# A change to a kernel

A Trainium2 kernel in Tile. Each change is traced through the code before it is run; then its result is given, and at the end why.

## The inputs

From the reference program:

~~~python
D_MODEL = 2048
BATCH = 1
SEQ = 256
DEPTH = 1
DEC_BATCH = 8
DEC_SEQ = 16
PAST_LEN = 128
CHUNK = 64
D_POOL = D_MODEL
POOL_WINDOWS = (2, 4, 8, 16)
N_POOL_GROUPS = len(POOL_WINDOWS)
POOL_GROUP = D_POOL // N_POOL_GROUPS
POOL_KEEP = max(POOL_WINDOWS) - 1
D_INNER = 2 * D_MODEL
SSD_HEAD_DIM = 64
SSD_HEADS = D_INNER // SSD_HEAD_DIM
SSD_GROUPS = 8
HEADS_PER_GROUP = SSD_HEADS // SSD_GROUPS
D_STATE = 128
CONV_W = 4
D_CONV = D_INNER + 2 * SSD_GROUPS * D_STATE
SSD_CHUNK = CHUNK
NORM_GROUP = D_INNER // SSD_GROUPS
D_FF = 4 * D_MODEL
N_BRANCH = 2
OFF_POOL = 0
OFF_Z = OFF_POOL + D_POOL
OFF_XBC = OFF_Z + D_INNER
OFF_DT = OFF_XBC + D_CONV
OFF_GATE = OFF_DT + SSD_HEADS
IN_COLS = OFF_GATE + N_BRANCH * D_MODEL
EPS = 1e-6
kernel_name = 'hybrid_pool_ssd_stream_step'
_drawn_inputs = setup_inputs
def setup_inputs(seed: int = 0) -> dict:
    key = jax.random.key(seed)
    ks = jax.random.split(key, 24)
    f32 = jnp.float32
    nrm = lambda k, shape, s: jax.random.normal(k, shape, f32) * s
    dt0 = jnp.exp(jax.random.uniform(ks[9], (DEPTH, SSD_HEADS), f32, math.log(1e-3), math.log(1e-1)))
    return {
        'x_prompt': nrm(ks[0], (BATCH, SEQ, D_MODEL), 1.0),
        'x_sample': nrm(ks[1], (DEC_BATCH, DEC_SEQ, D_MODEL), 1.0),
        'state_pool': nrm(ks[2], (DEPTH, DEC_BATCH, POOL_KEEP, D_POOL), 1.0),
        'state_conv': nrm(ks[3], (DEPTH, DEC_BATCH, CONV_W - 1, D_CONV), 1.0),
        'state_ssm': nrm(ks[4], (DEPTH, DEC_BATCH, SSD_HEADS, SSD_HEAD_DIM, D_STATE), 0.1),
        'w_in': nrm(ks[5], (DEPTH, D_MODEL, IN_COLS), D_MODEL ** -0.5),
        'pool_w': nrm(ks[6], (DEPTH, N_POOL_GROUPS, POOL_GROUP, POOL_GROUP), POOL_GROUP ** -0.5),
        'pool_scale': 1.0 + nrm(ks[7], (DEPTH, D_POOL), 0.1),
        'conv_w': nrm(ks[8], (DEPTH, CONV_W, D_CONV), CONV_W ** -0.5),
        'conv_b': nrm(ks[10], (DEPTH, D_CONV), 0.01),
        'dt_bias': dt0 + jnp.log(-jnp.expm1(-dt0)),
        'a_log': jnp.log(jax.random.uniform(ks[11], (DEPTH, SSD_HEADS), f32, 1.0, 16.0)),
        'd_skip': 1.0 + nrm(ks[12], (DEPTH, SSD_HEADS), 0.1),
        'ssd_norm': 1.0 + nrm(ks[13], (DEPTH, D_INNER), 0.1),
        'w_pool_proj': nrm(ks[14], (DEPTH, D_POOL, D_MODEL), D_POOL ** -0.5),
        'w_ssd_proj': nrm(ks[15], (DEPTH, D_INNER, D_MODEL), D_INNER ** -0.5),
        'w_out': nrm(ks[16], (DEPTH, D_MODEL, D_MODEL), D_MODEL ** -0.5),
        'g_mix_pre': 1.0 + nrm(ks[17], (DEPTH, D_MODEL), 0.1),
        'g_mix_post': 1.0 + nrm(ks[18], (DEPTH, D_MODEL), 0.1),
        'w_up': nrm(ks[19], (DEPTH, D_MODEL, D_FF), D_MODEL ** -0.5),
        'w_down': nrm(ks[20], (DEPTH, D_FF, D_MODEL), D_FF ** -0.5),
        'g_mlp_pre': 1.0 + nrm(ks[21], (DEPTH, D_MODEL), 0.1),
        'g_mlp_post': 1.0 + nrm(ks[22], (DEPTH, D_MODEL), 0.1),
    }
def setup_inputs(seed=0):
    import zlib
    import numpy as np
    out = dict(_drawn_inputs(seed))
    spreads = {}
    factors = {'conv_b': 3.425}
    for name, (base, spread) in spreads.items():
        noise = np.random.default_rng([zlib.crc32(name.encode()), seed]).standard_normal(out[name].shape)
        drawn = base * np.exp(spread * noise) if base else spread * noise
        out[name] = __import__('jax').numpy.asarray(drawn.astype(out[name].dtype))
    for name, factor in factors.items():
        out[name] = (out[name] * factor).astype(out[name].dtype)
    return out
~~~

## The kernel

This version passes the check below. Parts that the changes do not touch are left out, as marked.

~~~python
from contextlib import ExitStack, contextmanager, nullcontext
import concourse.bass as bass
import concourse.tile as tile
from concourse import mybir
F32 = mybir.dt.float32
F32R = mybir.dt.float32r
I32 = mybir.dt.int32
AF = mybir.ActivationFunctionType
ALU = mybir.AluOpType
PSUM = bass.MemoryType.PSUM
DRAM = bass.MemoryType.DRAM
P = 128
T = 384
TP = 256
NB = 8
TS_ = 16
DM = 2048
KD = DM // P
G = 8
NH = 64
EPS = 1e-6
WINDOWS = (2, 4, 8, 16)
MAGIC = 1597463007.0
NWARM = 6
C_IDENT, C_ONES, C_MASK, C_CM, C_BM = 0, 128, 256, 768, 1024
C_RC, C_SCAN, C_END = 1032, 1096, 1504
V_GPRE, V_GMLP, V_PSC, V_CW, V_CB, V_NRM, V_DSK, V_DTB, V_ALOG, V_PAR, V_END = 0, 16, 32, 48, 240, 288, 320, 352, 353, 354, 384
def build(ctx, tc, io):
    nc = tc.nc
    v, s, te, gp, sy = nc.vector, nc.scalar, nc.tensor, nc.gpsimd, nc.sync
    consts = ctx.enter_context(tc.tile_pool(name="consts", bufs=1))
    wpool = ctx.enter_context(tc.tile_pool(name="wpool", bufs=3))
    psm = ctx.enter_context(tc.tile_pool(name="psm", bufs=2, space=PSUM))
    pss = ctx.enter_context(tc.tile_pool(name="pss", bufs=6, space=PSUM))
    dram = ctx.enter_context(tc.tile_pool(name="dram", bufs=1, space=DRAM))
    cst = consts.tile([P, C_END], F32, name="cst")
    onesr = consts.tile([P, P], F32R, name="onesr")
    vec = consts.tile([P, V_END], F32, name="vec")
    ident = cst[:, C_IDENT : C_IDENT + P]
    ones = cst[:, C_ONES : C_ONES + P]
    def mmtile(name):
        return psm.tile([P, 512], F32, tag="mm", name=name)
    def sstile(name):
        return pss.tile([P, 512], F32, tag="ss", name=name)
    def behind(ins):
        return nullcontext() if ins is None else tc.issue_after(ins.ins)
    cut = [None, None]
    def wfetch(src, name):
        w = wpool.tile([P, 1024], F32, tag="w", name=f"w_{name}")
        sy.dma_start(w, src)
        return w, name
    def wsplit(f):
        w, name = f
        h = wpool.tile([P, 1024], F32R, tag="wh", name=f"wh_{name}")
        l = wpool.tile([P, 1024], F32R, tag="wl", name=f"wl_{name}")
        cut[0] = s.activation(h, w, AF.Copy)
        cut[1] = v.tensor_tensor(l, w, h.bitcast(F32), ALU.subtract)
        return h, l
    def dve_later():
        return behind(cut[1])
    @contextmanager
    def later():
        with behind(cut[0]), behind(cut[1]):
            yield
    def wload(src, name):
        return wsplit(wfetch(src, name))
    def woven(a):
        return a.rearrange("p (a n) -> p n a", a=2)
    def pairs(a):
        return a.rearrange("p (n a) -> p n a", a=2)
    def even_odd(a):
        return a.rearrange("p (n a) -> p a n", a=2)
    def halves(a):
        return a.rearrange("p (a n) -> p a n", a=2)
    def mm3w(out, wh, wl, xh, xl, first, last):
        return mm3(pairs(out), wh, wl, woven(xh), woven(xl), first, last)
    def mm3(out, wh, wl, xh, xl, first, last, **how):
        te.matmul(out, wh, xh, start=first, stop=False, **how)
        te.matmul(out, wh, xl, start=False, stop=False, **how)
        return te.matmul(out, wl, xh, start=False, stop=last, **how)
    last = [None]
    bank = [mmtile]
    chain = [False]
    def half(o, q, wl_, rhs):
        h, l = wl_
        with behind(last[0] if chain[0] else None):
            for k in range(8):
                i = q * 8 + k
                c = slice(k * P, k * P + P)
                ins = mm3w(o, h[:, c], l[:, c], rhs[i][0], rhs[i][1], i == 0, i == len(rhs) - 1)
        last[0] = ins
    queue, ready = [], []
    def take(src, name):
        if not queue and not ready:
            return wload(src, name)
        while queue and len(ready) < 3:
            ready.append((queue[0][1], wload(*queue.pop(0))))
        got, hl = ready.pop(0)
        assert got == name, (got, name)
        return hl
    steps = []
    def tick():
        for todo in steps:
            todo.pop(0)()
        steps[:] = [todo for todo in steps if todo]
    def proj(units, rhs, name, hook=None):
        o = bank[0](f"pj_{name}")[:, :T]
        for q, src in enumerate(units):
            half(o, q, take(src, f"{name}_{q}"), rhs)
            if hook:
                hook()
            tick()
        return o
    def moving(o, units, lhs, tail, done, pool=None, own=0, hook=None, mid=None, held=None):
        nk = 2 * len(units)
        n = len(units)
        def mm(b, wh, wl, k, k2):
            t = slice(b * P, b * P + P)
            c = slice(k2 * 512, k2 * 512 + 512)
            mh, ml = lhs[k][0][:, t], lhs[k][1][:, t]
            out, vh, vl = pairs(o[b]), woven(wh[:, c]), woven(wl[:, c])
            te.matmul(out, mh, vh, start=k == 0 and b != held, stop=False, skip_group_check=b == held)
            te.matmul(out, mh, vl, start=False, stop=False, skip_group_check=b == held)
            last[0] = te.matmul(out, ml, vh, start=False, stop=k == nk - 1, skip_group_check=b == held)
# ... lines 125 to 133 left out
        for kp in range(n - own, n):
            f, name = wfetch(*units[kp])
            h = pool.tile([P, 1024], F32R, name=f"eh_{name}")
            l = pool.tile([P, 1024], F32R, name=f"el_{name}")
# ... lines 138 to 148 left out
    def three(name):
        return [sstile(f"{name}_{b}") for b in range(3)]
    def newton(y, a, hm):
        v.tensor_scalar(y.bitcast(I32), hm.bitcast(I32), -0.5, MAGIC - 2.0**22 - 2.0**30, ALU.mult, ALU.add)
        for _ in range(3):
            v.tensor_tensor(a, y, y, ALU.mult)
            v.tensor_tensor(a, a, hm, ALU.mult)
            v.scalar_tensor_tensor(out=y, in0=a, scalar=1.5, in1=y, op0=ALU.add, op1=ALU.mult)
        return y
    def norm_bc(pool, sumsq, n, name, after=None):
        h = pool.tile([P, T], F32R, tag="nr", name=f"nh_{name}", bufs=2)
        l = pool.tile([P, T], F32R, tag="nr", name=f"nl_{name}", bufs=2)
# ... lines 161 to 168 left out
        a = pool.tile([P, T], F32, tag="nr", name=f"na_{name}", bufs=2)
        y = pool.tile([P, T], F32, tag="nr", name=f"ny_{name}", bufs=2)
        return newton(y, a, hm)
    a_scr = [dram.tile([P, T], F32, name=f"a_scr{i}") for i in range(32)]
    ma_scr = [dram.tile([P, T], F32, name=f"ma_scr{i}") for i in range(KD)]
    gb_scr = [dram.tile([P, T], F32, name=f"gb_scr{i}") for i in range(KD)]
    t_scr = [dram.tile([T, P], F32, name=f"t_scr{i}") for i in range(40)]
    d_scr = dram.tile([P, NH], F32, name="d_scr")
    cum_scr = dram.tile([NH, T], F32, name="cum_scr")
    dec_scr = dram.tile([NH, NB], F32, name="dec_scr")
    win = io["w_in"]
    def in_units(i):
        return [win[i - 5, 0], win[i - 5, 1]]
    main = ExitStack()
    small = main.enter_context(tc.tile_pool(name="small", bufs=1, side="right"))
    xgp = main.enter_context(tc.tile_pool(name="xgp", bufs=1, side="right"))
    rstd = small.tile([P, T], F32, name="rstd")
    yx = small.tile([P, 56], F32, name="yx")[:, :3]
    xg, xr = [], []
    pha = ExitStack()
    pa = pha.enter_context(tc.tile_pool(name="pha", bufs=2, reuse_waits="tile"))
    warm = pa.tile([P, 512], mybir.dt.bfloat16, name="warm", bufs=1)
    XW = T + 512
    x0 = pa.tile([P, 928], F32, name="x0g", bufs=1)[:, : KD + XW]
# ... lines 193 to 202 left out
    def xload(k, n):
        x = pa.tile([P, n, XW], F32, name=f"xw{k}", bufs=1)
        for j in range(n):
            for c in (slice(0, cuts[1]), slice(cuts[1], XW)) if k == 1 else (slice(0, XW),):
                sy.dma_start(x[:, j, c], io["xw"][k + j][:, c])
            xr.append(x[:, j, :T])
        eu[k] = x[:, 0, T:] if n == 1 else x[:, :, T:]
    def tload(b):
        x = pa.tile([P, DM], F32, name=f"xt{b}", bufs=1)
        sy.dma_start(x, io["x_tok"][b])
        xs3.append(x)
# ... lines 214 to 225 left out
    def xsplit(k):
        x = xr[k]
        h = xgp.tile([P, T], F32R, name=f"xgh{k}")
        l = xgp.tile([P, T], F32R, name=f"xgl{k}")
        g1 = x0[:, k : k + 1]
        s.activation(h, x, AF.Copy, scale=g1)
        xg.append((h, l))
        return v.scalar_tensor_tensor(
            out=l, in0=x, scalar=g1, in1=h.bitcast(F32), op0=ALU.mult, op1=ALU.subtract
        )
    early = [sstile(f"pj_p{n}")[:, :T] for n in range(4)]
    turn, low = [None], [None]
    def esplit(k):
        w = eu[k]
        n = 1 if k < 4 else 2
        h = wpool.tile([P, 1024], F32R, tag="wh", name=f"wh_e{k}")[:, : n * 512]
        l = wpool.tile([P, 1024], F32R, tag="wl", name=f"wl_e{k}")[:, : n * 512]
# ... lines 243 to 272 left out
    sx, hx, ax = (pa.tile([P, 3], F32, name=f"{n}x", bufs=1) for n in ("s", "h", "a"))
    def square(b, ins):
        with behind(ins):
            s.activation(xs3[b], xs3[b], AF.Square, accum_out=sx[:, b : b + 1])
# ... lines 277 to 293 left out
    dgh = pa.tile([P, 3, P], F32R, name="dgh", bufs=1)
    dgl = pa.tile([P, 3, P], F32R, name="dgl", bufs=1)
# ... lines 296 to 308 left out
    tok = small.tile([P, 11, NH], F32, name="tok")
    decb = small.tile([P, NH, NB], F32, name="decb")
    with tc.tile_pool(name="phc", bufs=1, reuse_waits="tile") as pc, tc.tile_pool(name="phc2", bufs=2, reuse_waits="tile") as pc2:
        pst = pc.tile([P, KD, NB, 15], F32, name="pst")
        gp.dma_start(pst, io["state_pool"])
        bufs = []
        for i in range(2):
            b = pc.tile([P, 640], F32, name=f"pbuf{i}")[:, :519]
            gp.memset(b[:, :15], 0.0)
            bufs.append(b)
        A = [
            (pc.tile([P, T], F32R, name=f"ah{n}"), pc.tile([P, T], F32R, name=f"al{n}")) for n in range(KD)
        ]
        dd = [[None] * 4 for _ in range(4)]
        def pool_tile(gi, k4):
# ... lines 324 to 338 left out
            stg = pc2.tile([P, 9, 15], F32, tag="stg", name=f"pstg{k}")
# ... lines 340 to 342 left out
            def rest():
                pool_rest(gi, k4, bf)
            return rest
        def pool_rest(gi, k4, bf):
# ... lines 347 to 351 left out
            while sh < w:
                nx = pc2.tile([P, 519], F32, tag="win", name=f"win{k}_{sh}")
# ... lines 354 to 356 left out
            d = pc2.tile([P, T], F32, tag="d", name=f"d{k}")
            v.scalar_tensor_tensor(
                out=d[:, :TP], in0=cur[:, 15:271], scalar=1.0 / w, in1=pv, op0=ALU.mult, op1=ALU.subtract
            )
            v.scalar_tensor_tensor(
                out=d[:, TP:].rearrange("p (b t) -> p b t", b=NB),
                in0=cur[:, 271:].rearrange("p (b t) -> p b t", b=NB)[:, :, 15:],
                scalar=1.0 / w,
# ... lines 365 to 367 left out
            )
            rc = cst[:, C_RC + gi * 16 : C_RC + gi * 16 + 16]
            v.tensor_tensor(d[:, :16], cur[:, 15:31], rc, ALU.mult)
            v.tensor_tensor(d[:, :16], d[:, :16], pv[:, :16], ALU.subtract)
            h = pc.tile([P, T], F32R, tag=f"dh{k4}", name=f"dh{k}", bufs=1)
            l = pc.tile([P, T], F32R, tag=f"dl{k4}", name=f"dl{k}", bufs=1)
# ... lines 374 to 376 left out
        def pool_map(gi, after=None):
            for hf in range(2):
                h, l = wload(io["pool_w"][gi, hf], f"pw{gi}_{hf}")
                for n2 in range(2):
                    n = gi * 4 + hf * 2 + n2
                    o = sstile(f"pw{n}")[:, :T]
                    with behind(after):
                        for k in range(4):
                            c = slice((n2 * 4 + k) * P, (n2 * 4 + k + 1) * P)
                            mm3w(o, h[:, c], l[:, c], dd[gi][k][0], dd[gi][k][1], k == 0, k == 3)
                    ah, al = (halves(a) for a in A[n])
                    sc = vec[:, V_PSC + n : V_PSC + n + 1]
                    s.activation(ah, even_odd(o), AF.Copy, scale=sc)
                    v.scalar_tensor_tensor(
                        out=al, in0=even_odd(o), scalar=sc, in1=ah.bitcast(F32), op0=ALU.mult, op1=ALU.subtract
                    )
        def gate_a(i):
            ps = proj([io["w_ga"][i, q] for q in range(2)], xg, f"ga{i}")
            sg = pc2.tile([P, T], F32, tag="sg", name=f"sg{i}", bufs=5)
            v.tensor_tensor(halves(sg), even_odd(ps), halves(rstd), ALU.mult)
            s.activation(sg, sg, AF.Sigmoid)
            return sg
        def pool_out(i, sg):
            ps = proj([io["w_pp"][i, q] for q in range(2)], A, f"pp{i}")
            v.tensor_tensor(halves(sg), even_odd(ps), halves(sg), ALU.mult)
            gp.dma_start(ma_scr[i], sg)
        def dt_phase(pb):
            ps = mmtile("pj_dt")[:, :T]
            for q in range(2):
                w = wpool.tile([P, 1024], F32, tag="w", name=f"w_dt{q}")
                hl = wpool.tile([P, 8, 2, NH], F32R, tag="wh", name=f"wh_dt{q}")
# ... lines 408 to 415 left out
            n64 = lambda nm: pb.tile([NH, T], F32, name=nm)
            dtb = vec[:NH, V_DTB : V_DTB + 1]
            alog = vec[:NH, V_ALOG : V_ALOG + 1]
            raw, ab, e, t1, t2, q = (n64(x) for x in ("raw", "ab", "e", "t1", "t2", "q"))
            nA = pb.tile([NH, 1], F32, name="nA")
            with behind(s.copy(halves(raw), even_odd(ps[NH:]))):
                s.activation(nA, alog, AF.Exp)
            v.tensor_tensor(halves(raw), even_odd(ps[:NH]), halves(raw), ALU.add)
            v.tensor_tensor(raw, raw, rstd[:NH], ALU.mult)
            s.activation(ab, raw, AF.Abs, bias=dtb)
# ... lines 426 to 438 left out
            v.tensor_scalar(dta, dt, nA, -1.0, ALU.mult, ALU.mult)
            v.tensor_tensor_scan(cum, cst[:NH, C_SCAN : C_SCAN + T], dta, 0.0, ALU.mult, ALU.add)
            sy.dma_start(cum_scr, cum)
            nb = n64("nb")
            tot = pb.tile([NH, 1], F32, name="tot")
            v.tensor_tensor(tot, cum[:, 127:128], cum[:, 255:256], ALU.add)
            v.tensor_scalar(nb[:, :P], cum[:, :P], cum[:, 127:128], None, ALU.subtract)
            v.tensor_scalar(we[:, :P], cum[:, :P], tot, -1.0, ALU.subtract, ALU.mult)
            v.tensor_scalar(we[:, P:TP], cum[:, P:TP], cum[:, 255:256], -1.0, ALU.subtract, ALU.mult)
            cs = cum[:, TP:].rearrange("h (b t) -> h b t", b=NB)
            last = cs[:, :, TS_ - 1 : TS_]
            v.tensor_tensor(
                we[:, TP:].rearrange("h (b t) -> h b t", b=NB), last.to_broadcast([NH, NB, TS_]), cs, ALU.subtract
            )
            s.activation(we, we, AF.Exp)
            v.tensor_tensor(dtw, dt, we, ALU.mult)
            s.activation(nb[:, TP:], cum[:, TP:], AF.Exp)
            dec = pb.tile([NH, NB], F32, name="dec")
            s.activation(dec, last.squeeze(2), AF.Exp)
            sy.dma_start(dec_scr, dec)
            sy.dma_start(decb, dec_scr.partition_broadcast(P))
            srcs = [cum[:, i * P : i * P + P] for i in range(3)] + [dt[:, i * P : i * P + P] for i in range(3)]
            srcs += [dtw[:, i * P : i * P + P] for i in range(3)] + [nb[:, :P], nb[:, TP:]]
            return srcs
        def dt_turn(srcs):
            for r in range(2):
                part = srcs[r * 8 : r * 8 + 8]
                o = sstile(f"tk{r}")
                for i, a in enumerate(part):
                    te.transpose(o[:, i * NH : i * NH + NH], a, ident[:NH, :NH])
                v.tensor_copy(
                    tok[:, r * 8 : r * 8 + len(part), :].rearrange("p a h -> p (a h)"), o[:, : len(part) * NH]
                )
        waiting = []
        for gi in range(4):
            for k4 in range(4):
                rest = pool_tile(gi, k4)
                if gi == 1 and k4 < 2:
                    waiting.append(rest)
                else:
                    rest()
                if gi and k4 == (gi == 1):
                    if gi == 1:
                        bank[0] = sstile
                        sg = []
                        for i in range(4):
                            sg.append(gate_a(i))
                            if waiting:
                                with later():
                                    waiting.pop(0)()
                        bank[0] = mmtile
                    pool_map(gi - 1, last[0])
        srcs = dt_phase(pc)
        pool_map(3)
        for nb in range(4):
# ... lines 494 to 499 left out
    def gate_b(i, pool, tag, hook=None):
        ps = proj([io["w_gb"][i, q] for q in range(2)], xg, f"gb{i}", hook)
        t = pool.tile([P, T], F32, tag=tag, name=f"gbt{i}")
        with later():
            v.tensor_tensor(halves(t), even_odd(ps), halves(rstd), ALU.mult)
            s.activation(t, t, AF.Sigmoid)
        gp.dma_start(gb_scr[i], t)
    with tc.tile_pool(name="phd", bufs=2, reuse_waits="tile") as pd, tc.tile_pool(
        name="phd1", bufs=1, reuse_waits="tile"
    ) as pd1:
        cst_ = pd1.tile([P, 48, 9, 3], F32, name="cstate")
        gp.dma_start(cst_, io["state_conv"])
        cbuf = []
        for i in range(3):
            b = pd1.tile([P, 24, 19], F32, name=f"cbuf{i}")
            gp.memset(b[:, 0, :3], 0.0)
            cbuf.append(b)
        seg = lambda a: a.rearrange("p (b t) -> p b t", b=24)
        ncv = [0]
        def conv_in(ui, c, hook=None):
# ... lines 520 to 522 left out
            with later():
                for a in range(2):
                    c12 = slice(a * 12, a * 12 + 12)
                    v.tensor_tensor(
                        b[:, c12, 3:],
# ... lines 528 to 531 left out
            with later() if 3 < ncv[0] <= 6 else nullcontext():
                s.copy(b[:, 16:, :3], cst_[:, c, 1:])
            s.copy(b[:, 1:16, :3], b[:, 0:15, 16:])
            s.copy(cst_[:, c], b[:, 15:, 16:])
            return b
        silu = [None]
        def taps(b, c, tag, nb):
            a = pd.tile([P, T], F32, tag="cacc", name=f"cacc{c}")
            w = lambda j: vec[:, V_CW + c * 4 + j : V_CW + c * 4 + j + 1]
            s.activation(seg(a), b[:, :, 0:16], AF.Copy, scale=w(0))
            for j in range(1, 4):
                v.scalar_tensor_tensor(
                    out=seg(a), in0=b[:, :, j : j + 16], scalar=w(j), in1=seg(a), op0=ALU.mult, op1=ALU.add
                )
            o = pd.tile([P, T], F32, tag=tag, name=f"xs{c}", bufs=nb)
            silu[0] = s.activation(o, a, AF.Silu, bias=vec[:, V_CB + c : V_CB + c + 1])
            return o
        def conv(ui, c, tag, nb, hook=None):
            return taps(conv_in(ui, c, hook), c, tag, nb)
        def doubled(o, src):
            for q in range(2):
                gp.dma_start(o[q::2], src.rearrange("(l t) n -> t l n", l=2))
        tokd = pd.tile([P, 2, NH], F32, name="tokd", bufs=1)
        gp.dma_start(d_scr, tok[:, 8])
        doubled(tokd, d_scr)
        def turned(src, i, o, od):
            xb, scr = [], t_scr[i]
            def turn():
                xb.append(pd.tile([P, T], F32, tag="xb", name=f"xb{i}"))
                v.transpose(xb[0], src)
            def spread():
                for q in range(4):
                    p32 = slice(q * 32, q * 32 + 32)
                    gp.dma_start(
                        scr[:, p32].rearrange("(j a) b -> a j b", a=32),
                        xb[0][p32].rearrange("p (j b) -> p j b", b=32),
                    )
            wait = [lambda: None] if i < 32 else []
            nb = o.shape[1]
            def fetch():
                gp.dma_start(o, scr[: nb * P].rearrange("(b t) n -> t b n", b=nb))
                doubled(od, scr[TP:])
            steps.append(wait + [turn, spread, fetch])
        def xturned(D, g, j):
            S = D.p[j // 2]
            if j % 2 == 0:
                S.xT = pd.tile([P, 2, 3, P], F32, tag="xT", name=f"xT{S.nm}", bufs=1)
                S.xD = pd.tile([P, 2, 2, P], F32, tag="xD", name=f"xD{S.nm}", bufs=1)
            turned(D.xs[j], g * 4 + j, S.xT[:, j % 2], S.xD[:, :, j % 2])
        def lump(fn):
            with behind(last[0]):
                last[0] = fn()
        class Pair:
            pass
        def pload(S):
            S.hs = pd.tile([P, NB, 2 * P], F32, tag="hs", name=f"hs{S.nm}")
            gp.dma_start(S.hs, io["ssm"][S.qd])
        def cload(S):
            S.cbcs = []
            for q in range(2):
                cbc = pd.tile([P, 2, T], F32, tag="cbc", name=f"cbc{S.nm}_{q}")
                s.dma_start(cbc, cum_scr[S.h0 + q * 2 : S.h0 + q * 2 + 2, :].partition_broadcast(P))
                S.cbcs.append(cbc)
        def t_cb(D):
            D.cb = sstile(f"cb{D.g}")
            for sb, t0, c0, n in ((0, 0, 0, 256), (1, P, 256, P), (2, TP, T, P)):
                i = te.matmul(
                    D.cb[:, c0 : c0 + n], D.BT[:, sb * P : sb * P + P], D.CT[:, t0 : t0 + n], start=True, stop=True
                )
            return i
        def t_yi(S):
            S.yi = S.py[:, 256:]
            for c in range(4):
                for r in range(2):
                    i = te.matmul(
                        S.yi[c * 32 : c * 32 + 32, :],
                        S.D.Cm[:, r, c * 32 : c * 32 + 32],
                        S.hs[:, 2 * c + r, :],
                        start=r == 0,
                        stop=r == 1,
                    )
            return i
        def t_yT(S):
            S.Ys = []
            for q in range(2):
                Y = sstile(f"Y{S.nm}_{q}")
                i = te.transpose(Y[:, TP:T], S.yis[:, q], ident)
                S.Ys.append(Y)
            return i
        def t_Y(S):
            for q, Y in enumerate(S.Ys):
                for sb, e0, c0, n in ((0, 0, 0, TP), (1, TP, P, P), (2, T, TP, P)):
                    for c in range(4):
                        i = te.matmul(
                            Y[c * 32 : c * 32 + 32, c0 : c0 + n],
                            S.xdt[:, q, sb, c * 32 : c * 32 + 32],
                            S.E[:, q * 2 + c // 2, e0 : e0 + n],
                            start=False,
                            stop=sb > 0,
                            skip_group_check=True,
                        )
            return i
        def t_pp(S, py):
            S.pp = py[:, :256]
            for b in range(2):
                for bl, xl in ((0, 0), (0, 1), (1, 0)):
                    i = te.matmul(
                        pairs(S.pp),
                        S.D.Bhl[:, bl, b, :],
                        S.xhl[:, xl, :, b, :].rearrange("p j n -> p n j"),
                        start=b + bl + xl == 0,
                        stop=b + bl == 2,
                        skip_group_check=True,
                    )
            return i
        def bside(D):
            D.Bhl = pd.tile([P, 2, 2, P], F32R, tag="Bhl", name=f"Bhl{D.g}", bufs=1)
            D.Bd = pd.tile([P, 2, 2, P], F32R, tag="Bd", name=f"Bd{D.g}", bufs=1)
            sign = vec[:, V_PAR + 1 : V_PAR + 2]
            with dve_later():
                s.activation(D.Bhl[:, 0], D.Bt, AF.Copy)
                v.tensor_tensor(D.Bhl[:, 1], D.Bt, D.Bhl[:, 0].bitcast(F32), ALU.subtract)
                s.activation(D.Bd[:, 0], D.BD, AF.Copy, scale=sign)
                v.scalar_tensor_tensor(
                    out=D.Bd[:, 1], in0=D.BD, scalar=sign, in1=D.Bd[:, 0].bitcast(F32), op0=ALU.mult, op1=ALU.subtract
                )
        def cside(D):
            D.Cm = pd.tile([P, 2, P], F32, tag="Cm", name=f"Cm{D.g}", bufs=1)
            v.tensor_tensor(
                D.Cm,
                D.CT[:, TP:].unsqueeze(1).to_broadcast([P, 2, P]),
                cst[:, C_CM : C_CM + 256].rearrange("p (a t) -> p a t", a=2),
                ALU.mult,
            )
        def mside(D):
            D.cbm = pd.tile([P, 512], F32, tag="cbm", name=f"cbm{D.g}", bufs=1)
            v.tensor_tensor(D.cbm, D.cb, cst[:, C_MASK : C_MASK + 512], ALU.mult)
        def yside(S):
            S.yis = pd.tile([P, 2, P], F32, tag="yis", name=f"yis{S.nm}", bufs=1)
            S.ready = v.tensor_tensor(
                S.yis.rearrange("p j (h q) -> p (j h) q", h=2),
                S.yi.rearrange("p (h q) -> p h q", h=4),
                tok[:, 10, S.h0 : S.h0 + 4].unsqueeze(2).to_broadcast([P, 4, 64]),
                ALU.mult,
            )
        def xside(S):
            S.xdt = pd.tile([P, 2, 3, P], F32, tag="xdt", name=f"xdt{S.nm}", bufs=1)
            for q in range(2):
                tv = S.xT[:, q].rearrange("p b (h q) -> p b h q", h=2)
                for o, i, nb in ((S.xdt, 3, 3), (S.xT, 6, 2)):
                    done = v.tensor_tensor(
                        o[:, q, :nb].rearrange("p b (h q) -> p b h q", h=2),
                        tv[:, :nb],
                        tok[:, i : i + nb, S.h0 + q * 2 : S.h0 + q * 2 + 2].unsqueeze(3).to_broadcast([P, nb, 2, 64]),
                        ALU.mult,
                    )
            xD = S.xD.rearrange("p l j (h q) -> p l (j h) q", h=2)
            with behind(done):
                v.tensor_tensor(
                    xD, xD, tokd[:, :, S.h0 : S.h0 + 4].unsqueeze(3).to_broadcast([P, 2, 4, 64]), ALU.mult
                )
        def hside(S):
            S.xhl = pd.tile([P, 2, 2, 2, P], F32R, tag="xhl", name=f"xhl{S.nm}", bufs=1)
            S.split = s.activation(S.xhl[:, 0], S.xT[:, :, :2], AF.Copy)
            v.tensor_tensor(S.xhl[:, 1], S.xT[:, :, :2], S.xhl[:, 0].bitcast(F32), ALU.subtract)
            S.xd = pd.tile([P, 2, 2, P], F32R, tag="xd", name=f"xd{S.nm}", bufs=1)
            with behind(S.split):
                s.activation(S.xd, S.xD, AF.Copy)
            v.scalar_tensor_tensor(
                out=S.xd,
                in0=S.xD,
                scalar=vec[:, V_PAR : V_PAR + 1],
                in1=S.xd.bitcast(F32),
                op0=ALU.mult,
                op1=ALU.subtract,
            )
        def eside(S, q):
            if q == 0:
                S.E = pd.tile([P, 4, 512], F32, tag="E", name=f"E{S.nm}", bufs=1)
            for hh in (q * 2, q * 2 + 1):
                ch = S.cbcs[q][:, hh % 2]
                for row, t0, e0 in ((0, 0, 0), (9, P, P), (1, P, TP), (2, TP, T)):
                    s.activation(
                        S.E[:, hh, e0 : e0 + P],
                        ch[:, t0 : t0 + P],
                        AF.Relu,
                        bias=tok[:, row, S.h0 + hh : S.h0 + hh + 1],
                        scale=-1.0,
                    )
        def expside(S):
            s.activation(S.E, S.E, AF.Exp, scale=-1.0)
        def fside(S, h2):
            Eq = S.E[:, h2 * 2 : h2 * 2 + 2]
            with dve_later():
                v.tensor_tensor(Eq, Eq, S.D.cbm.unsqueeze(1).to_broadcast([P, 2, 512]), ALU.mult)
        def dside(S):
            hv = S.hs.rearrange("p b (h q) -> p b h q", h=4)
            dv = decb[:, S.h0 : S.h0 + 4, :].rearrange("p h b -> p b h").unsqueeze(3)
            with dve_later():
                v.tensor_tensor(hv, hv, dv.to_broadcast([P, NB, 4, 64]), ALU.mult)
        def state(S):
            def t_su():
                su = [sstile(f"su{S.nm}_{q}") for q in range(4)]
                for l in range(2):
                    for part in range(2):
                        for q in range(4):
                            t = slice(q * 32, q * 32 + 32)
                            i = te.matmul(
                                pairs(su[q][:, l * 256 : l * 256 + 256]),
                                S.D.Bd[t, part, l],
                                S.xd[t, l].rearrange("p j n -> p n j"),
                                start=part == 0,
                                stop=part == 1,
                            )
                for q in range(4):
                    hr = S.hs[:, q::4].rearrange("p h (a n) -> p h a n", a=2)
                    v.tensor_tensor(hr, hr, su[q].rearrange("p (h n a) -> p h a n", h=2, a=2), ALU.add)
                return i
            lump(t_su)
            gp.dma_start(io["new_ssm_s"][S.qd], S.hs)
        def final(S):
            D, g = S.D, S.g
            pe = pd.tile([P, 2, P], F32, tag="pe", name=f"pe{S.nm}", bufs=1)
            s.copy(pe, even_odd(S.pp))
            s.dma_start(io["new_ssm_p"][S.qd], pe.rearrange("p j n -> p (j n)"))
            if S.jp == 0:
                D.ssum = pd.tile([P, T], F32, tag="ssum", name=f"ssum{g}", bufs=1)
            for q, j in enumerate(S.js):
                x, z = D.xs[j], D.zs[j]
                v.scalar_tensor_tensor(
                    out=x,
                    in0=x,
                    scalar=vec[:, V_DSK + g * 4 + j : V_DSK + g * 4 + j + 1],
                    in1=S.Ys[q][:, :T],
                    op0=ALU.mult,
                    op1=ALU.add,
                )
                v.tensor_tensor(z, z, x, ALU.mult)
                if j == 0:
                    s.activation(D.ssum, z, AF.Square)
                else:
                    qs = pd.tile([P, T], F32, tag="ysq", name=f"ysq{g}_{j}")
                    s.activation(qs, z, AF.Square)
                    gp.tensor_tensor(D.ssum, D.ssum, qs, ALU.add)
        def finish(D):
            bc = norm_bc(pd, D.ssum, 512, f"g{D.g}", last[0])
            for j in range(4):
                i = D.g * 4 + j
                z = D.zs[j]
                v.scalar_tensor_tensor(
                    out=z, in0=z, scalar=vec[:, V_NRM + i : V_NRM + i + 1], in1=bc, op0=ALU.mult, op1=ALU.mult
                )
                gp.dma_start(a_scr[i], z)
        def pair(D, jp):
            S = Pair()
            S.D, S.g, S.jp, S.js = D, D.g, jp, (jp * 2, jp * 2 + 1)
            S.nm, S.qd = f"{D.g}_{jp}", D.g * 2 + jp
            S.h0 = S.qd * 4
            return S
        chain[0] = True
        for g in range(G):
            cs = [g * 4, 32 + g, g * 4 + 1, 40 + g, g * 4 + 2, g * 4 + 3]
            names = [f"x{c}" for c in cs] + [f"z{g}_{j}" for j in range(4)]
            queue.extend((in_units(17 + g * 10 + i)[q], f"{nm}_{q}") for i, nm in enumerate(names) for q in range(2))
        queue.extend((io["w_gb"][i, q], f"gb{i}_{q}") for i in range(KD) for q in range(2))
        queue.extend((io["w_ssd"][i, q], f"sp{i}_{q}") for i in range(KD) for q in range(4))
        queue.extend((io["w_out"][nb, kp], f"wo{nb}_{kp}") for nb in range(4) for kp in range(8 if nb < 3 else 3))
        prev = None
        for g in range(G + 1):
            if g == G:
                S = prev.p[1]
# ... lines 803 to 809 left out
                    [lambda: fside(S, 0), lambda: fside(S, 1)],
                    [],
                ]
                def between():
                    with later():
                        for fn in work.pop(0):
                            fn()
                for i in range(4):
                    gate_b(i, pd, "cacc", between)
                py = mmtile("pp_last")
                lump(lambda: t_pp(prev.p[1], py))
                lump(lambda: t_yT(prev.p[1]))
                lump(lambda: t_Y(prev.p[1]))
                state(prev.p[1])
                final(prev.p[1])
                for i in range(4, 8):
                    gate_b(i, pd, "cacc")
                finish(prev)
                break
            u0 = 17 + g * 10
            D = Pair()
            D.g = g
            D.p = [pair(D, jp) for jp in range(2)]
            D.xs, D.zs = [], []
            b0 = conv_in(u0, g * 4)
            def first():
                D.xs.append(taps(b0, g * 4, "xs", 6))
            seen = []
            def first_behind():
                seen.append(1)
                if len(seen) == 2:
                    with later():
                        first()
                    xturned(D, g, 0)
            if g:
                first()
                xside(prev.p[1])
                hside(prev.p[1])
                xturned(D, g, 0)
                eside(prev.p[1], 0)
            D.BT = conv(u0 + 1, 32 + g, "BT", 2, None if g else first_behind)
            D.Bt = pd.tile([P, 2, P], F32, tag="Bt", name=f"Bt{g}", bufs=1)
            D.BD = pd.tile([P, 2, P], F32, tag="BD", name=f"BD{g}", bufs=1)
            turned(D.BT, 32 + g, D.Bt, D.BD)
            if g:
                eside(prev.p[1], 1)
                expside(prev.p[1])
            cload(D.p[0])
            D.xs.append(conv(u0 + 2, g * 4 + 1, "xs", 6))
            xturned(D, g, 1)
            pload(D.p[0])
            if g:
                dside(prev.p[1])
                fside(prev.p[1], 0)
            D.CT = conv(u0 + 3, 40 + g, "CT", 2)
            D.done = silu[0]
            if g:
                fside(prev.p[1], 1)
            cside(D)
            b2 = conv_in(u0 + 4, g * 4 + 2)
            S = D.p[0]
            S.py = mmtile(f"py{S.nm}")
            if g:
                lump(lambda: t_pp(prev.p[1], S.py))
            lump(lambda: t_cb(D))
            if g:
                lump(lambda: t_yT(prev.p[1]))
                lump(lambda: t_Y(prev.p[1]))
            lump(lambda: t_yi(S))
            mside(D)
            yside(S)
            if g:
                state(prev.p[1])
                final(prev.p[1])
            D.xs.append(taps(b2, g * 4 + 2, "xs", 6))
            with nullcontext() if g else behind(S.ready):
                xside(S)
                hside(S)
            xturned(D, g, 2)
            D.xs.append(conv(u0 + 5, g * 4 + 3, "xs", 6))
            xturned(D, g, 3)
            with nullcontext() if g else behind(D.done):
                eside(S, 0)
            def zproj(j):
                ps = proj(in_units(u0 + 6 + j), xg, f"z{g}_{j}")
                z = pd.tile([P, T], F32, tag="zs", name=f"zs{g}_{j}", bufs=8)
                with later():
                    v.tensor_tensor(halves(z), even_odd(ps), halves(rstd), ALU.mult)
                    s.activation(z, z, AF.Silu)
                D.zs.append(z)
            zproj(0)
            with nullcontext() if g else behind(S.split):
# ... lines 902 to 907 left out
            zproj(1)
            pload(D.p[1])
            fside(S, 0)
            fside(S, 1)
            zproj(2)
            if g:
                finish(prev)
            zproj(3)
            S1 = D.p[1]
            S1.py = mmtile(f"py{S1.nm}")
            lump(lambda: t_pp(S, S1.py))
            lump(lambda: t_yT(S))
            lump(lambda: t_Y(S))
            lump(lambda: t_yi(S1))
            yside(S1)
            state(S)
            final(S)
            prev = D
        gp.dma_start(io["new_conv"], cst_)
    ms_ = []
    mpool = ExitStack()
    with ExitStack() as phe:
        pe1 = phe.enter_context(tc.tile_pool(name="phe", bufs=1, reuse_waits="tile"))
        pe2 = phe.enter_context(tc.tile_pool(name="phe2", bufs=4, reuse_waits="tile"))
        pe4 = phe.enter_context(tc.tile_pool(name="phe4", bufs=2, reuse_waits="tile"))
        ab = []
        def aload():
            for i in (len(ab), len(ab) + 1):
                a = pe2.tile([P, T], F32, tag="ar", name=f"ar{i}")
                sy.dma_start(a, a_scr[i])
                h = pe1.tile([P, T], F32R, name=f"abh{i}")
                l = pe1.tile([P, T], F32R, name=f"abl{i}")
                with later():
                    s.activation(h, a, AF.Copy)
                    v.tensor_tensor(l, a, h.bitcast(F32), ALU.subtract)
                ab.append((h, l))
        for i in range(8, KD):
            gate_b(i, pe4, "gbt", aload)
        chain[0] = False
        main.close()
        mp = mpool.enter_context(tc.tile_pool(name="mp", bufs=1, side="right", reuse_waits="tile"))
        for i in range(KD):
            ma, gb = (mp.tile([P, T], F32, tag=f"{n}r", name=f"{n}r{i}", bufs=2) for n in ("ma", "gb"))
            gp.dma_start(ma, ma_scr[i])
            gp.dma_start(gb, gb_scr[i])
            ps = proj([io["w_ssd"][i, q] for q in range(4)], ab, f"sp{i}")
            h = mp.tile([P, T], F32R, name=f"mh{i}")
            l = mp.tile([P, T], F32R, name=f"ml{i}")
            v.tensor_tensor(halves(gb), even_odd(ps), halves(gb), ALU.mult)
            v.tensor_tensor(ma, ma, gb, ALU.add)
            s.activation(h, ma, AF.Copy)
            v.tensor_tensor(l, ma, h.bitcast(F32), ALU.subtract)
            ms_.append((h, l))
    res = ctx.enter_context(tc.tile_pool(name="res", bufs=1, reuse_waits="tile"))
    x1 = res.tile([P, 3, DM], F32, name="x1")
    r2 = res.tile([P, T], F32, name="r2")
    root = [None, None]
    def postnorm(pool, st, b, name, doubled=False):
        pre, ms, rt, y = (pool.tile([P, 1], F32, tag=f"n{i}", name=f"n{i}_{name}{b}", bufs=3) for i in range(4))
# ... lines 967 to 978 left out
        return y
    blk = lambda i: slice(i * 512, i * 512 + 512)
    for b in range(3):
        sy.dma_start(x1[:, b, :], io["x_tok"][b])
    NE = 4
    pg0 = ctx.enter_context(tc.tile_pool(name="pg0", bufs=1, reuse_waits="tile"))
    xs2 = []
    def xtiles(pool, n):
        for _ in range(n):
            k = len(xs2)
            xs2.append((pool.tile([P, T], F32R, name=f"x1h{k}"), pool.tile([P, T], F32R, name=f"x1l{k}")))
    xtiles(pg0, NE)
    with tc.tile_pool(name="phf", bufs=1, side="right", reuse_waits="tile") as pf, tc.tile_pool(
        name="phf2", bufs=2, side="right", reuse_waits="tile"
    ) as pf2:
        hm = pf.tile([P, 3, DM], F32, name="hm")
        st = pf.tile([P, 3, 4], F32, name="st1")
        st2 = pf.tile([P, 3, 4], F32, name="st2")
        phk = ExitStack()
        pk = phk.enter_context(tc.tile_pool(name="phk", bufs=1, reuse_waits="tile"))
        ys = [None] * 3
        ca, cd = [None], [None]
        def act(fn):
            with behind(ca[0]):
                ca[0] = fn()
        def dve(fn):
            with behind(cd[0]):
                cd[0] = fn()
        def residual(b, i):
            xb = x1[:, b, blk(i)]
            dve(
                lambda: v.scalar_tensor_tensor(
                    out=xb, in0=hm[:, b, blk(i)], scalar=ys[b], in1=xb, op0=ALU.mult, op1=ALU.add
                )
            )
        def square(b, i):
            q = pf2.tile([P, 512], F32, tag="q", name=f"q2_{b}_{i}", bufs=1)
            act(lambda: s.activation(q, x1[:, b, blk(i)], AF.Square, accum_out=st2[:, b, i : i + 1]))
        A, L = [], []
        def turn(o, blocks, ks):
            with behind(last[0]):
                j = 0
                for k in ks:
                    for b in blocks:
                        i = te.transpose(o[:, j * P : j * P + P], x1[:, b, k * P : k * P + P], ident)
                        j += 1
            last[0] = i
        def early_turn():
            j = len(A)
            A.append(sstile(f"trm{j}"))
            turn(A[j], (0, 1), (2 * j, 2 * j + 1))
        def late_turn():
            i = len(L)
            L.append(sstile(f"trl{i}"))
            turn(L[i], (2,), range(4 * i, 4 * i + 4))
        def part(k, late):
            i = k % 4 if late else k % 2
            o = L[k // 4] if late else A[k // 2]
            t = slice(P, 192) if late else slice(0, P)
            n = P if late else TP
            g1 = vec[:, V_GMLP + k : V_GMLP + k + 1]
            h, l = (halves(a)[:, :, t] for a in xs2[k])
            return halves(o[:, i * n : i * n + n]), h, l, g1
        def hi(ks, late):
            for k in ks:
                src, h, l, g1 = part(k, late)
                act(lambda: s.activation(h, src, AF.Copy, scale=g1))
        def lo(ks, late):
            for k in ks:
                src, h, l, g1 = part(k, late)
                dve(
                    lambda: v.scalar_tensor_tensor(
                        out=l, in0=src, scalar=g1, in1=h.bitcast(F32), op0=ALU.mult, op1=ALU.subtract
                    )
                )
        def first_turns():
            early_turn()
            early_turn()
            hi(range(4), False)
            lo(range(4), False)
        for nb in range(4):
            gpo = pf2.tile([P, 512], F32, tag="gpo", name=f"gpo{nb}", bufs=1)
# ... lines 1061 to 1063 left out
            def scaled(b, nb, o, gpo):
                return v.tensor_tensor(hm[:, b, blk(nb)], o[b], gpo, ALU.mult)
            def done(b):
                q = pf2.tile([P, 512], F32, tag="q", name=f"q1_{nb}_{b}", bufs=1)
# ... lines 1068 to 1097 left out
        pga = ctx.enter_context(tc.tile_pool(name="pga", bufs=1, reuse_waits="tile"))
# ... lines 1099 to 1103 left out
        def weft(a, t):
            return halves(a)[:, :, t].rearrange("p a n -> p n a")
        def prod(ns, ks, t=slice(0, 192)):
            with behind(last[0]):
                for k in ks:
# ... lines 1109 to 1139 left out
        def chained(src, name):
            w, _ = wfetch(src, name)
            h = wpool.tile([P, 1024], F32R, tag="wh", name=f"wh_{name}")
            l = wpool.tile([P, 1024], F32R, tag="wl", name=f"wl_{name}")
            act(lambda: s.activation(h, w, AF.Copy))
            dve(lambda: v.tensor_tensor(l, w, h.bitcast(F32), ALU.subtract))
            return h, l
# ... lines 1147 to 1190 left out
        dgh = pf.tile([P, 3, P], F32R, name="dgh2")
        dgl = pf.tile([P, 3, P], F32R, name="dgl2")
# ... lines 1193 to 1209 left out
    with tc.tile_pool(name="phg", bufs=1, reuse_waits="tile") as pg, tc.tile_pool(
        name="phg2", bufs=2, reuse_waits="tile"
    ) as pg2:
        hacc = pg.tile([P, 3, DM], F32, name="hacc")
        gpo = pg.tile([P, DM], F32, name="gpo2")
        gp.dma_start(gpo, io["g_mlp_post"].partition_broadcast(P))
        s.activation(gpo, gpo, AF.Copy, scale=-0.5)
        st3 = pg.tile([P, 3, 4], F32, name="st3")
        pg.tile([P, 112], F32, name="pad_e")
        NC = 8
        for c8 in range(NC):
            hh = []
            for f8 in range(8):
                f = c8 * 8 + f8
                ps = ups[f] if f < 3 else proj([io["w_up"][f, 0], io["w_up"][f, 1]], xs2, f"up{f}")
                t = pg2.tile([P, T], F32, tag="t", name=f"ht{f}")
# ... lines 1226 to 1230 left out
                h = pg2.tile([P, T], F32R, tag=f"hh{f8}", name=f"hh{f}", bufs=1)
                l = pg2.tile([P, T], F32R, tag=f"hl{f8}", name=f"hl{f}", bufs=1)
# ... lines 1233 to 1235 left out
            for nb in range(4):
# ... lines 1237 to 1241 left out
                def done(b):
# ... lines 1243 to 1252 left out
                    q = pg2.tile([P, 512], F32, tag="q3", name=f"q3_{nb}_{b}")
# ... lines 1254 to 1257 left out
                    if b == 0:
                        pg.tile([P, 128], F32, name="pad_z")
                    z3 = pg.tile([P, 512], F32, name=f"z3_{b}")
# ... lines 1261 to 1285 left out
    same = (i[:, None] // TS_) == (i[None, :] // TS_)
# ... lines 1287 to 1302 left out
def _tiles(np, w, cols):
    kt = w.shape[0] // P
    return np.stack([w[:, c : c + P].reshape(kt // 8, 8, P, P).transpose(0, 2, 1, 3).reshape(kt // 8, P, 1024) for c in cols])
def _moving(np, w):
    r, c = w.shape
    return np.ascontiguousarray(
        w.reshape(r // 256, 2, P, c // 512, 256, 2).transpose(3, 0, 2, 1, 5, 4)
    ).reshape(c // 512, r // 256, P, 1024)
def kernel(**inputs):
# ... lines 1312 to 1323 left out
    vec = np.zeros((P, V_END), np.float32)
# ... lines 1325 to 1373 left out
    io = {k: nc.dram_tensor(k, x.shape, F32, kind="ExternalInput").ap() for k, x in d.items()}
    for k, shp in outs.items():
        io[k] = nc.dram_tensor(k, shp, F32, kind="ExternalOutput").ap()
# ... lines 1377 to 1395 left out
~~~

## The check

Each version is built for the chip and then run in the instruction-level simulator with its race detector on. The run must end, and the outputs must be finite and agree with the reference within bounds. A version can fail by a data race, a semaphore race, a deadlock, NaN or inf, wrong values, a read of memory that it has not written, or a refusal by the build. The simulator fills memory that was never written with NaN and refuses most reads of bytes that still belong to an earlier tile. Tile gives a tile its slot at its first write; tiles of one tag take their slots in the order in which the code first writes them, while other ready work may be reordered; a deadlock over slots is found when the kernel is built.

## Change 1, to the kernel above

~~~diff
--- before.py
+++ after.py
@@ -469,6 +469,10 @@
                 v.tensor_copy(
                     tok[:, r * 8 : r * 8 + len(part), :].rearrange("p a h -> p (a h)"), o[:, : len(part) * NH]
                 )
+                if r == 0:
+                    turned_ = o.rearrange("p (a h) -> p a h", a=8)[:, 1:8:3]
+                    for lo, hi in ((0, 64), (64, 0)):
+                        v.tensor_copy(tok[lo : lo + 64, 1:8:3, :], turned_[hi : hi + 64])
         waiting = []
         for gi in range(4):
             for k4 in range(4):
@@ -569,7 +573,9 @@
             wait = [lambda: None] if i < 32 else []
             nb = o.shape[1]
             def fetch():
-                gp.dma_start(o, scr[: nb * P].rearrange("(b t) n -> t b n", b=nb))
+                gp.dma_start(o[:, 0:nb:2], scr[: nb * P].rearrange("(b t) n -> t b n", b=nb)[:, 0:nb:2])
+                gp.dma_start(o[:64, 1], scr[P + 64 : TP])
+                gp.dma_start(o[64:, 1], scr[P : P + 64])
                 doubled(od, scr[TP:])
             steps.append(wait + [turn, spread, fetch])
         def xturned(D, g, j):
@@ -618,18 +624,36 @@
                 i = te.transpose(Y[:, TP:T], S.yis[:, q], ident)
                 S.Ys.append(Y)
             return i
-        def t_Y(S):
-            for q, Y in enumerate(S.Ys):
-                for sb, e0, c0, n in ((0, 0, 0, TP), (1, TP, P, P), (2, T, TP, P)):
-                    for c in range(4):
+        def fence(i, done):
+            info = mybir.DependencyInfo(mybir.DependencyClass.Sync, mybir.DependencyReason.DATA)
+            for d in done:
+                tc.add_manual_dep(i.ins, d.ins.name, info, reason="row tiles of a bank")
+        def t_Y(S, ph):
+            if ph == 0:
+                S.half = []
+            for sb, parts in enumerate(
+                (
+                    ((0, 0, TP, 0), (1, 64, 192, 64)),
+                    ((1, TP, P, P), (0, TP + 64, 64, 192)),
+                    ((0, T, 64, TP), (1, T + 64, 64, TP + 64)),
+                )
+            ):
+                for half, e0, n, c0 in parts:
+                    q = half ^ ph
+                    r = slice(half * 64, half * 64 + 64)
+                    for h in range(2):
                         i = te.matmul(
-                            Y[c * 32 : c * 32 + 32, c0 : c0 + n],
-                            S.xdt[:, q, sb, c * 32 : c * 32 + 32],
-                            S.E[:, q * 2 + c // 2, e0 : e0 + n],
+                            S.Ys[q][h * 64 : h * 64 + 64, c0 : c0 + n],
+                            S.xdt[r, q, sb, h * 64 : h * 64 + 64],
+                            S.E[r, q * 2 + h, e0 : e0 + n],
                             start=False,
                             stop=sb > 0,
                             skip_group_check=True,
                         )
+                        if ph == 0:
+                            S.half.append(i)
+                        else:
+                            fence(i, S.half)
             return i
         def t_pp(S, py):
             S.pp = py[:, :256]
@@ -665,7 +689,12 @@
             )
         def mside(D):
             D.cbm = pd.tile([P, 512], F32, tag="cbm", name=f"cbm{D.g}", bufs=1)
-            v.tensor_tensor(D.cbm, D.cb, cst[:, C_MASK : C_MASK + 512], ALU.mult)
+            mask = cst[:, C_MASK : C_MASK + 512]
+            v.tensor_tensor(D.cbm, D.cb, mask, ALU.mult)
+            for lo, hi in ((0, 64), (64, 0)):
+                v.tensor_tensor(
+                    D.cbm[lo : lo + 64, TP:T], D.cb[hi : hi + 64, TP:T], mask[hi : hi + 64, TP:T], ALU.mult
+                )
         def yside(S):
             S.yis = pd.tile([P, 2, P], F32, tag="yis", name=f"yis{S.nm}", bufs=1)
             S.ready = v.tensor_tensor(
@@ -819,8 +848,9 @@
                 py = mmtile("pp_last")
                 lump(lambda: t_pp(prev.p[1], py))
                 lump(lambda: t_yT(prev.p[1]))
-                lump(lambda: t_Y(prev.p[1]))
+                lump(lambda: t_Y(prev.p[1], 0))
                 state(prev.p[1])
+                lump(lambda: t_Y(prev.p[1], 1))
                 final(prev.p[1])
                 for i in range(4, 8):
                     gate_b(i, pd, "cacc")
@@ -874,8 +904,10 @@
             lump(lambda: t_cb(D))
             if g:
                 lump(lambda: t_yT(prev.p[1]))
-                lump(lambda: t_Y(prev.p[1]))
+                lump(lambda: t_Y(prev.p[1], 0))
             lump(lambda: t_yi(S))
+            if g:
+                lump(lambda: t_Y(prev.p[1], 1))
             mside(D)
             yside(S)
             if g:
@@ -917,8 +949,9 @@
             S1.py = mmtile(f"py{S1.nm}")
             lump(lambda: t_pp(S, S1.py))
             lump(lambda: t_yT(S))
-            lump(lambda: t_Y(S))
+            lump(lambda: t_Y(S, 0))
             lump(lambda: t_yi(S1))
+            lump(lambda: t_Y(S, 1))
             yside(S1)
             state(S)
             final(S)
~~~

### Trace

1. The diff, hunk by hunk.
- `dt_turn`: for `r == 0`, two VectorE copies from PSUM tile `tk0` (tag "ss") into `tok` rows 1, 4, 7 with partition halves exchanged.
- `fetch`: one GpSimd DMA becomes three; block 1 of `o` (`S.xT[:, j % 2]` or `D.Bt`) is loaded with halves exchanged from `t_scr`.
- `fence` and `t_Y(S, ph)`: 64-row by 64-column matmuls into `S.Ys[q]`, two phases, manual Sync edges.
- `mside`: two more `tensor_tensor` ops rewrite `D.cbm[:, 256:384]` from `D.cb` and `mask`.
- Three call sites: `t_Y` split into phase 0 and phase 1, with `state` or `t_yi` in between.

2. `dt_turn`. Part 0 holds `srcs[0:8]`: rows 0-2 cum, 3-5 dt, 6-7 dtw blocks 0 and 1. `1:8:3` gives rows 1, 4, 7: cum, dt, dtw of token block 1. `o` is [128, 512], and 8 × 64 columns are all written by the transposes. After the copies, `tok[p, 1]` holds token 128 + (p+64 mod 128). Source is PSUM, destination SBUF fp32, one input each, partition starts 0 and 64. Readers of those rows: `eside` row 1, `xside` rows 3:6 and 6:8. Row 8 (`d_scr`) and row 10 are untouched. All three readers need the exchanged order, checked below.

3. `fetch`. For x, `nb = 3`: `0:3:2` loads blocks 0 and 2; `o[:64, 1]` takes `scr[192:256]`, `o[64:, 1]` takes `scr[128:192]`. For B, `nb = 2`: `0:2:2` loads block 0, block 1 likewise exchanged. Every byte of `o` is written, all rows read were written by `spread`. `xside` multiplies block 1 by rows 4 and 7, in the same exchanged order. `t_pp` contracts `Bhl[:, bl, 1]` with `xhl[..., 1, :]` over partitions; both are permuted alike, so the sum stands.

4. `E` columns 256:384. `eside` entry `(1, P, TP)` uses bias `tok[:, 1]`, now per exchanged token; `ch` is broadcast over partitions. `mside` writes `cbm[0:64, 256:384]` from `cb[64:128]` and `mask[64:128]`, and the reverse. `D.cb` is PSUM, `mask` SBUF, so only one SBUF tensor input exists and both inputs start at the same partition `hi`; the two-SBUF-input hang described in the Trainium skill page "VectorE: DVE Perf Modes" needs two SBUF inputs in different quadrants. `fside` multiplies matching orders. The layout is consistent.

5. Coverage of `t_Y`. Half `h` covers output partitions `h*64..h*64+63` with head `q*2+h`, matching the old `c // 2`.
- sb 0: rows 0-63 (s = 0..63), columns 0:256. Rows 64-127 (s = 64..127), E 64:256 into columns 64:256; t < 64 is masked.
- sb 1: rows 64-127 are s = 128..191, E 256:384 into columns 128:256. Rows 0-63 are s = 192..255, E 320:384 into 192:256.
- sb 2: rows 0-63, E 384:448 into 256:320; rows 64-127, E 448:512 into 320:384; sequences of 16 tokens do not straddle 64.
The skipped blocks rest on a causal and block-diagonal mask; `_consts` is partly left out. The printed arithmetic agrees.

6. Written-bits. `t_yT` writes `Y[:, 256:384]` by an fp32 transpose, and the old `t_Y` with `start=False` overwrote columns 0:256 and added on 256:384, so the transpose clears the bank's bits and sets its own. Phase 0, `q = half`: `Ys[0]` gets columns 0:256 (overwrite), 192:256 and 256:320 (add). `Ys[1]` gets 64:256 (overwrite), 128:256 and 320:384 (add). Phase 1: `Ys[1]` columns 0:256 from half 0, where 0:64 are clear and overwrite while 64:256 add; `Ys[0]` from half 1 adds everywhere. Each 64-partition output sets bits only on its own two quadrants. Every column 0:384 is written once first, and any later write to it accumulates. Is any bit cleared between phases? `t_yi` writes `S.py` (tag "mm") and `t_su` writes `su[q]`, live tiles in other banks. No clear reaches `Ys`.

7. Row tiles in one bank. The skill page "PSUM — Partial Sum Buffer" states that different row tiles must not write one bank at once and that software must synchronise them. Within a phase each bank sees one row tile only: phase 0 has `Ys[0]` rows 0-63, `Ys[1]` rows 64-127. Between phases, `fence(i, S.half)` joins each of the 12 phase-1 matmuls with all 12 phase-0 matmuls by a Sync edge.

8. Direction of the edge. The call is `add_manual_dep(i.ins, d.ins.name, ...)` with `i` the later matmul. If it read "i before d", it would form a cycle with `lump`'s ordering. The first argument is the instruction object just traced and the second a name, which fits recording on `i` a dependency on the named `d`; `issue_after` likewise adds an edge to the earlier instruction from each later one. Under that reading the fence closes step 7. The builder's code is not printed, so this remains a small risk.

9. Transpose against phase 0. `t_yT` is a full 128-row tile writing `Y[:, 256:384]`, followed with queue order only by 64-row matmuls in the same bank. Their rows overlap the full tile's rows, so they are not disjoint row tiles running side by side; the skill page "TensorE: Matmul & The Clock Gate" states matmuls start and end in program order. For `Ys[0]` rows 0-63 and `Ys[1]` rows 64-127 both share array rows with the transpose. A detector treating differing row tiles strictly could flag this; it is the open point. After phase 1, `final` reads `Ys` on VectorE, an ordinary tracked dependency, and slot reuse waits on that read.

10. Slots, tag "ss", 6 buffers. Last group: `Ys` 2 plus `su` 4 equals 6, as before. `state(prev.p[1])` now precedes phase 1; `su` needs four free slots, `cb` was released at `mside` earlier, and `Ys` are held until `final` in both versions. Phase 1 follows `t_su` on TensorE and needs no new slot. In the loop, the order `t_cb`, `t_yT`, phase 0, `t_yi`, phase 1, `mside`, `state`: `cb` 1 plus `Ys` 2, then `su` needs `cb` released by `mside`, whose three ops depend on `t_cb` and on work traced earlier, such as `fside`'s reads of the previous `cbm`. No cycle.

11. `bufs=1` tags. Phase 1 reads `prev.p[1].xdt` and `E` before `xside(S)` and `eside(S, 0)` are traced. In the last group lines 803-809 are left out; phase 1 still precedes `final`, and no later pair reallocates. At the third site, the next `xside(prev.p[1])` comes in the following trip. `S.half` is per pair and reset at `ph == 0`. `mside(D)` rewrites `cbm` after `fside(prev.p[1], 1)` was traced. No stale read.

12. Forecast. The exchange is applied consistently to `tok` rows 1, 4, 7, `xT`, `Bt` and `cbm`; coverage and written-bits hold; slots are unchanged. The riskiest new access is phase 1 writing a bank that the other row tile wrote in phase 0, closed by `fence(i, S.half)`. The remaining risks, in order, are a bank conflict between the transpose and the first 64-row matmul, then a build refusal over the manual edge or the partition-shifted ops. The version is expected to pass.

Verdict before the run: it passes the check (chance of passing: 72 in 100).

### Result

The version failed with a data race.

~~~text
PsumBankConflict: PSUM bank conflict (core 0): PE WRITE(Y0_0_1_4998) and the earlier PE WRITE(Y0_0_1_4998) both use PSUM bank 2, partitions 0-31, and nothing orders them: the earlier instruction is PE instruction #3063 and engine PE is only synchronized with PE instructions through #2996. PSUM collision: two Tensor Engine matmuls from different row tiles (stationary operands at SBUF partitions 64 and 0, tiling mode 64x64) write the same PSUM bank quadrant (partitions 0-63 and 0-63) without ordering. The PE array runs different row tiles of one tiling mode concurrently; on trn2 this is NRT error 1004 (PSUM_COLLISION) at 4 or more fp32 columns per matmul and silently wrong sums at 1-2 columns.
Prior Instruction I-5010 :  PE Matmult out=[dt.float32@Y0_0_1_4998_set+320:[[512, 64], [1, 64]]] in=[dt.float32@E0_0_4680_set+132544:[[2048, 64], [1, 64]], dt.float32@xdt0_0_4591_set+49792:[[768, 64], [1, 64]]] start_tensor_calc=False stop_tensor_calc=True tile_size=(64, 64) tile_position=(64, 0) 
Current Instruction I-5020 :  PE Matmult out=[dt.float32@Y0_0_1_4998_set:[[512, 64], [1, 256]]] in=[dt.float32@E0_0_4680_set+1024:[[2048, 64], [1, 256]], dt.float32@xdt0_0_4591_set+384:[[768, 64], [1, 64]]] start_tensor_calc=False stop_tensor_calc=False tile_size=(64, 64) tile_position=(0, 0) 
~~~

## Trying a fix

The message sets I-5020, in phase 1, against I-5010, in phase 0. Both write bank 2 of `Y0_0_1`, from row tiles 0 and 64. I-5010 writes column 320, the `half` 1, `h` 0 product of `sb` 2; its `h` 1 twin and the eight matmuls of `t_yi` separate it from I-5020. PE is synchronized with itself only through #2996, short of #3063. So the edges that `fence(i, S.half)` records gave no completion wait, and queue order does not keep row tiles apart. The change's `q = half ^ ph` brings the second row tile into the bank. A repair can supply a wait that Tile does emit: PE to another engine and back, here once per bank. Inside `t_Y` one place serves all three call sites. Separate PSUM tiles would need four beside `su`'s four, above six.

~~~diff
--- before.py
+++ after.py
@@ -625,11 +625,5 @@
                 S.Ys.append(Y)
             return i
-        def fence(i, done):
-            info = mybir.DependencyInfo(mybir.DependencyClass.Sync, mybir.DependencyReason.DATA)
-            for d in done:
-                tc.add_manual_dep(i.ins, d.ins.name, info, reason="row tiles of a bank")
         def t_Y(S, ph):
-            if ph == 0:
-                S.half = []
             for sb, parts in enumerate(
                 (
@@ -651,8 +645,7 @@
                             skip_group_check=True,
                         )
-                        if ph == 0:
-                            S.half.append(i)
-                        else:
-                            fence(i, S.half)
+            if ph == 0:
+                for q, Y in enumerate(S.Ys):
+                    v.tensor_copy(S.yis[:, q, :3], Y[:, 192:384:64])
             return i
         def t_pp(S, py):
~~~

Each copy reads columns 192, 256 and 320 on all partitions, so it waits for the bank's last phase-0 matmuls. Every phase-1 matmul covers one of those columns and must wait for that read. The columns are already written, and `S.yis` is dead after `t_yT`, so no slot or space is added. Risks are a refusal of the mid-accumulation read, a schedule order that breaks elsewhere, or a fault in the later call sites that the first stop hid. Chance of passing: 80 in 100.

The patched version passed the check.

The run confirms that the two `tensor_copy` reads order phase 1 behind phase 0 for the race detector; the patched version was not run on a chip. This cures the fault: PE waits for VectorE, which waited for PE. Removing `fence` was not tested alone. `t_su` needs no mending, since each of its row tiles has its own `su` tile.

## Why change 1 failed

The rule is in the message and in the Trainium skill page "PSUM — Partial Sum Buffer": two different row tiles of one tiling mode must not write one bank and quadrant at once, and software must synchronise them. A run on the chip would end with error 1004 whenever these writes overlap. The earlier kernel needed no such wait: its `t_Y` contracted over all 128 partitions, in one row tile.

The trace in hindsight. Step 7 found the right pair; step 8 closed it wrongly: "Under that reading the fence closes step 7." It tested only the direction of the edge and assumed that a Sync edge between two `te.matmul` instructions yields a wait for completion. The printed code shows `i` and every `d` on TensorE, and between the phases only `t_yi`, or `state`. Neither makes phase 1 wait for phase 0 through another engine. That called for much more doubt than "a small risk".

Step 12 repeated it, "closed by `fence(i, S.half)`", and put the transpose conflict first among the remaining risks. Step 9's open point, the transpose against phase 0, stands unchanged in the patched version and was not flagged; the message limits the hazard to row tiles of one tiling mode. The layout, coverage and written-bit counts of steps 2 to 6 hold.

To carry over. When a change splits matmuls into different row tiles of one tiling mode that write the same quadrant of one PSUM bank, check that the later one waits for completion of the earlier one, or give each row tile its own PSUM tile. A read on another engine that waits for the earlier writes, and that the later writes must wait for, is one way to get the wait; here a manual Sync edge from matmul to matmul left the writes unordered.
